# A change to a kernel

A Trainium2 kernel in raw Bass. Each change is traced through the code before it is run; then its result is given, and at the end why.

## The inputs

From the reference program:

~~~python
D_MODEL = 1024
BATCH = 1
SEQ = 512
DEPTH = 1
EPS = 1e-6
N_MOD = 6
CONV_WIDTH = D_MODEL
CONV_KERNEL = 31
MLSTM_HEADS = 4
MLSTM_HEAD_DIM = D_MODEL // MLSTM_HEADS
MLSTM_WIDTH = MLSTM_HEADS * MLSTM_HEAD_DIM
QK_CONV = 4
CHUNK = 64
D_FF = ((8 * D_MODEL + 3 * 256 - 1) // (3 * 256)) * 256
N_GLU = 2 * CONV_WIDTH
N_QK = 2 * MLSTM_WIDTH
N_V = MLSTM_WIDTH
N_O = MLSTM_WIDTH
N_IF = 2 * MLSTM_HEADS
N_MERGE = 2 * D_MODEL
N_IN = N_GLU + N_QK + N_V + N_O + N_IF + N_MERGE
IN_SPLITS = (N_GLU, N_GLU + N_QK, N_GLU + N_QK + N_V, N_GLU + N_QK + N_V + N_O,
             N_GLU + N_QK + N_V + N_O + N_IF)
F_BIAS_OFFSET = N_GLU + N_QK + N_V + N_O + MLSTM_HEADS
DEPTH_2 = 2
N_MIXERS = 3
BLOCK = 128
ROPE_THETA = 500000.0
ROPE_FRAC = 4
NEG_INF = -1e30
A_HEADS = 8
A_QK_DIM = 128
A_ROPE_DIM = A_QK_DIM // ROPE_FRAC
A_NOPE_DIM = A_QK_DIM - A_ROPE_DIM
A_V_DIM = 128
A_KV_RANK = 256
IDX_HEADS = 16
IDX_DIM = 64
TOPK_MAX = 256
B_HEADS = 16
B_KV_HEADS = 4
B_WINDOW = 128
def setup_inputs(seed=0):
    out = dict(first_inputs(seed))
    for name, value in second_inputs(seed + 1).items():
        if name != "x":
            out[name + "_2"] = value
    return out
def setup_inputs(seed=0):
    import zlib
    import numpy as np
    out = dict(_drawn_inputs(seed))
    spreads = {}
    factors = {'conv_dw_b': 5.385,
     'conv_ln_b': 8.0,
     'b_conv_pw': 5.262,
     'qk_conv_b': 8.0,
     'mlstm_norm_g': 3.018,
     'g_mem_2': 8.0,
     'g_final_2': 8.7,
     'a_kv_norm_2': 8.0,
     'b_sinks_2': 30.759,
     'f_conv_b_2': 17.639,
     'g_ffn_2': 8.0}
    for name, (base, spread) in spreads.items():
        noise = np.random.default_rng([zlib.crc32(name.encode()), seed]).standard_normal(out[name].shape)
        drawn = base * np.exp(spread * noise) if base else spread * noise
        out[name] = __import__('jax').numpy.asarray(drawn.astype(out[name].dtype))
    for name, factor in factors.items():
        out[name] = (out[name] * factor).astype(out[name].dtype)
    return out
~~~

## The kernel

This version passes the check below. Parts that the changes do not touch are left out, as marked.

~~~python
from contextlib import ExitStack
import concourse.bass as bass
import concourse.mybir as mybir
import numpy as np
F32 = mybir.dt.float32
F32R = mybir.dt.float32r
I32 = mybir.dt.int32
ACT = mybir.ActivationFunctionType
ALU = mybir.AluOpType
AX = mybir.AxisListType.X
P = 128
T = 512
TB = T // P
D = 1024
DT = D // P
# ... lines 16 to 48 left out
    first, loaded, split, before, n, count = {}, {}, [], [], 0, [0, 0]
    for name, jobs in STAGES:
        first[name] = n
# ... lines 52 to 58 left out
FIRST, LOADED, JOB_SPLIT, SPLITS_BEFORE = job_table()
# ... lines 60 to 138 left out
class Steps:
    def __init__(self, eng, sem):
        self.eng, self.sem, self.base, self.n = eng, sem, 0, 0
    def did(self, ins):
        ins.then_inc(self.sem, 1)
        self.n += 1
    def settle(self, but=0):
        if not isinstance(self.base, int) or self.n > but:
            self.eng.wait_ge(self.sem, self.base + self.n - but)
# ... lines 148 to 153 left out
def build(nc, io):
    ctx = ExitStack()
    with ctx:
# ... lines 157 to 206 left out
        v_bias = trig[:, 2:4, :].rearrange("p a b -> p (a b)")
# ... lines 208 to 225 left out
        w_split = [split_region(f"w_split{p}", 2, DT * 2 * P) for p in range(2)]
# ... lines 227 to 237 left out
        RING = 4
# ... lines 239 to 266 left out
        banks = [ctx.enter_context(nc.psum_tensor(f"bank{i}", [P, T], F32)) for i in range(8)]
        weights_in = [sem("weights_in0"), sem("weights_in1")]
# ... lines 269 to 271 left out
        hi_ready = [sem("hi_ready0"), sem("hi_ready1")]
        lo_ready = [sem("lo_ready0"), sem("lo_ready1")]
        product_done = [sem("product_done0"), sem("product_done1")]
        bank_free = [sem("bank_free0"), sem("bank_free1")]
        act_steps, dve_steps, pool_steps = sem("act_steps"), sem("dve_steps"), sem("pool_steps")
        S = {n: sem(n) for n in (
            "start_ready mix_square0 mix_square1 rows_inverse rows_spread half_upper half_lower rows_ready "
            "mem_square mem_ready x_in ada_rows_done ada_rows_copied ada_first_done ada_begun ada_summed ada_copied ada_cols_done "
            "gates_zero gate_cum gate_ready cols_in cons_in consts_in pos_in vbias_in vbias_sums mem_in out_written pads_zero silu_c_ready modg_ready angle_ready "
            "square_ready square_used root_ready norm_ready norm_scaled norm_hi hid_hi_ready hid_ready sig_ready qk_raw conv4_begun conv4_ready conv_begun conv_taken "
            "softplus_ready g_turned decay_ready g_cols_ready nm_ready em_ready "
# ... lines 283 to 299 left out
        def slot(p, kc, n):
            return wslots[:, p * SLOT:p * SLOT + kc * n].rearrange("p (c n) -> p c n", n=n)
        JOBS = dict(STAGES)
        SIZE = {name: (OUT_K * P if name in ("a_out", "b_out") else DT * 2 * P) for name in SPLIT}
# ... lines 304 to 306 left out
        def pairs(eng, name, first=0, end=None):
# ... lines 308 to 316 left out
        def one(name, j):
            n = FIRST[name] + j
            return n % 2, n // 2
# ... lines 320 to 358 left out
        def norm_split(act, name, shift=None, first=0, end=DT):
            for c in range(first, end):
                n = SPLIT_TILES_BEFORE[name] + c
                act.wait_ge(S["norm_scaled"], n + 1)
# ... lines 363 to 395 left out
        def late_dve(dve, steps, norm, name, gate=None):
# ... lines 397 to 414 left out
            for j in range(DT):
# ... lines 416 to 418 left out
                dve.wait_ge(product_done[p], use + 1)
# ... lines 420 to 429 left out
                nc.vector.scalar_tensor_tensor(out=h_split[1][:, j, :], in0=bank, scalar=late_gain(norm, j), in1=h_split[0][:, j, :].bitcast(F32),
                                               op0=ALU.mult, op1=ALU.subtract).then_inc(S["late_ready"], 1)
# ... lines 432 to 453 left out
        def norm_dve(dve, steps, name, src, dst, gain, shift=None):
# ... lines 455 to 471 left out
        def norm_dve_split(dve, steps, name, src, gain, shift=None):
# ... lines 473 to 476 left out
            def scaled(c):
                if c >= 2:
                    dve.wait_ge(S["norm_ready"], TILES_BEFORE[name] + c - 1)
                nc.vector.scalar_tensor_tensor(out=banks[6 + c % 2][:], in0=src[:, c, :], scalar=gain(c), in1=root(name)[:],
                                               op0=ALU.mult, op1=ALU.mult).then_inc(S["norm_scaled"], 1)
            def lower(c):
                n = SPLIT_TILES_BEFORE[name] + c
                dve.wait_ge(S["norm_scaled"], n + 1)
# ... lines 485 to 544 left out
        def _(sp):
            w_in = io["w_in"].rearrange("(c p) n -> p c n", p=P)
            sp.dma_start(cols[:], io["columns"]).then_inc(S["cols_in"], 16)
            sp.dma_start(cons[:, 0:EARLY_CONSTS], io["constants"][:, 0:EARLY_CONSTS]).then_inc(S["cons_in"], 16)
            def fetch(name, kc, width, pieces, i, u, p):
                for lo, hi, src in pieces:
                    sp.dma_start(slot(p, kc, width)[:, :, lo:hi], src[:, :, 2 * i + u, :]).then_inc(weights_in[p], 16)
            def load(name, kc, width, pieces, also=None):
# ... lines 553 to 561 left out
                for i, u, p, use in pairs(sp, name, first):
                    if split:
                        sp.wait_ge(lo_ready[p], SPLITS_BEFORE[n0 + u] + i)
                    else:
                        sp.wait_ge(product_done[p], use)
# ... lines 567 to 569 left out
            def slot_free(n):
                p = n % 2
                before = slot_before(n)
                if JOB_SPLIT[before]:
                    sp.wait_ge(lo_ready[p], SPLITS_BEFORE[n])
                else:
                    sp.wait_ge(product_done[p], before // 2 + 1)
            def cut(w, lo, hi, n):
                return w[:, :, lo:hi].rearrange("p c (j n) -> p c j n", n=n)
            def load_one(name, j, kc, width, pieces):
                p, use = one(name, j)
                slot_free(FIRST[name] + j)
                for lo, hi, src in pieces:
                    sp.dma_start(slot(p, kc, width)[:, :, lo:hi], src).then_inc(weights_in[p], 16)
# ... lines 584 to 590 left out
            def load_glu(j):
# ... lines 592 to 594 left out
                sp.dma_start(slot(p, 1, DT * 2 * P)[:, 0, :], io["w_glu"][j]).then_inc(weights_in[p], 16)
            for half in range(2):
                sp.dma_start(xT[:, 4 * half:4 * half + 4, :].rearrange("p a b -> p (a b)"),
                             io["x"][:, 4 * T * half:4 * T * (half + 1)]).then_inc(x_first_in[half], 16)
            for c in range(DT):
                sp.dma_start(ada_first[c], io["w_ada_first"][c]).then_inc(ada_first_in[c], 16)
# ... lines 601 to 603 left out
            sp.dma_start(cons[:, EARLY_CONSTS:], io["constants"][:, EARLY_CONSTS:]).then_inc(S["consts_in"], 16)
# ... lines 605 to 616 left out
            sp.dma_start(memT, io["mem"].rearrange("(c p) t -> p c t", p=P)).then_inc(S["mem_in"], 16)
            sp.wait_ge(S["num_ready"], HEADS)
            sp.dma_start(pos_int, io["positions"]).then_inc(S["pos_in"], 16)
            load("conv_pw", DT, 2 * P, [(0, 2 * P, cut(io["w_conv_pw"][0].rearrange("(c p) n -> p c n", p=P), 0, D, 2 * P))])
            load("mix_out", DT, 2 * P, [(0, 2 * P, cut(io["w_out"][0].rearrange("(c p) n -> p c n", p=P), 0, D, 2 * P))])
            def load_mem(k):
# ... lines 623 to 626 left out
                sp.dma_start(mem_weights[k], io["w_mem_kv_2"][k].rearrange("(c p) n -> p c n", p=P)).then_inc(S["mem_weights_in"], 16)
# ... lines 628 to 645 left out
            for c in range(2):
                sp.dma_start(slot(p, 2, D).rearrange("p c (h n) -> p c h n", n=P)[:, c, :, 32:P], uk[:, c]).then_inc(weights_in[p], 16)
# ... lines 648 to 658 left out
            for c in range(LAST_POOL, DT):
                sp.wait_ge(S["norm_ready"], TILES_BEFORE["last"] + c - LAST_POOL + 1)
                sp.dma_start(io["out"].rearrange("(c p) t -> p c t", p=P)[:, c, :], xT[:, c, :]).then_inc(S["out_written"], 16)
            sp.wait_ge(S["out_written"], 16 * DT)
        @block.tensor
        def _(pe):
            def job(p, kc, width, rhs, tiles):
# ... lines 666 to 670 left out
                last.then_inc(product_done[p], 1)
            def product(name, kc, width, rhs, tiles=2, norm=None):
                def turn(i, u, p, use):
                    pe.wait_ge(weights_in[p], weights_of(name, u, i))
# ... lines 675 to 697 left out
            def split_job(p, kc, width, rhs, waits, tiles=2, split=None, between=(), late=None):
# ... lines 699 to 712 left out
                last.then_inc(product_done[p], 1)
            def split_product(name, kc, width, rhs, waits, tiles=2, also=None, norm=None, split=None):
                def turn(i, u, p, use):
                    pe.wait_ge(lo_ready[p], SPLITS_BEFORE[FIRST[name] + u] + i + 1)
# ... lines 717 to 721 left out
            def late_product(name, norm, late=True):
                for i, u, p, use in turn_of(name, 0):
                    pe.wait_ge(lo_ready[p], SPLITS_BEFORE[FIRST[name] + u] + 1)
                    pe.wait_ge(bank_free[p], use + 1)
                    split_job(p, DT, 2 * P, h_parts, ("late_ready", LATE_TILES[norm]) if u == 0 else None, late=norm if late and u == 0 else None)
                for i, u, p, use in pairs(pe, name, 1):
                    pe.wait_ge(lo_ready[p], SPLITS_BEFORE[FIRST[name] + u] + i + 1)
                    pe.wait_ge(bank_free[p], use + 1)
                    split_job(p, DT, 2 * P, h_parts, None)
            def start_split(name, j):
                p, use = one(name, j)
                pe.wait_ge(lo_ready[p], SPLITS_BEFORE[FIRST[name] + j] + 1)
                pe.wait_ge(bank_free[p], use + 1)
                return p
            def start_one(name, j):
                p, use = one(name, j)
                pe.wait_ge(weights_in[p], LOADED[FIRST[name] + j])
                pe.wait_ge(bank_free[p], use + 1)
                return p
            def product_one(name, j, kc, sizes, rhs, width=T):
                p = start_one(name, j)
                w = slot(p, kc, sum(sizes))
# ... lines 744 to 748 left out
                last.then_inc(product_done[p], 1)
            h_parts = lambda c, part: h_split[part][:, c, :]
# ... lines 751 to 775 left out
            def shift_scale(c):
# ... lines 777 to 786 left out
                last.then_inc(S["ada_rows_done"], 1)
            def to_columns(c):
                pe.wait_ge(S["ada_rows_copied"], c + 1)
                if c:
                    pe.wait_ge(S["norm_scaled"], c)
# ... lines 792 to 795 left out
            def start_next(name, j):
                p, use = one(name, j)
                pe.wait_ge(lo_ready[p], SPLITS_BEFORE[FIRST[name] + j] + 1)
# ... lines 799 to 804 left out
                    last = nc.tensor.matmul(banks[7][:, at:at + 1], ada_sums[:, m * P:(m + 1) * P], con("one", 1), start=True, stop=True)
                last.then_inc(S["ada_cols_done"], 1)
            p, use = one("glu", 0)
            w = [w_split[p][:, part, :].rearrange("p (c n) -> p c n", n=2 * P) for part in range(2)]
            def first_part(c, m):
                if (c, m) == (0, 0):
                    pe.wait_ge(S["half_lower"], 1)
                    pe.wait_ge(bank_free[p], use + 1)
                if (c, m) == (DT // 2, 0):
                    pe.wait_ge(lo_ready[p], SPLITS_BEFORE[FIRST["glu"]] + 1)
                if m == 0:
                    pe.wait_ge(S["norm_ready"], c + 1)
                for wp, hp in ((0, 0), (0, 1), (1, 0)):
                    last = nc.tensor.matmul(banks[2 * p + m][:], w[wp][:, c, m * P:(m + 1) * P], h_parts(c, hp),
# ... lines 819 to 824 stand in the diff
                if c < 2:
                    keep_clock(2, P)
                if c == 0:
                    pe.wait_ge(S["pads_zero"], 1)
# ... lines 829 to 854 stand in the diff
                    modulation((j - 3) // 2)
            for j in range(8):
                split_job(start_next("qk", j), DT, 2 * P, h_parts, None)
                if j % 2:
                    modulation((j + 5) // 2)
            split_job(start_next("gates", 0), DT, P, h_parts, None, tiles=1)
            for j in range(4):
# ... lines 862 to 864 left out
                else:
                    pe.wait_ge(S["half_lower"], 3)
                    pe.wait_ge(bank_free[p], use + 1)
                w = [w_split[p][:, part, :].rearrange("p (c n) -> p c n", n=2 * P) for part in range(2)]
                for b in range(TB):
                    for c in range(DT):
                        if (j, b, c) == (0, 0, DT // 2):
                            pe.wait_ge(lo_ready[p], SPLITS_BEFORE[FIRST["v"]] + 1)
                        for hp, wp in ((0, 0), (0, 1), (1, 0)):
                            last = nc.tensor.matmul(banks[2 * p + b // 2][:, (b % 2) * 2 * P:(b % 2 + 1) * 2 * P],
                                                    h_split[hp][:, c, b * P:(b + 1) * P], w[wp][:, c, :],
                                                    start=(c == 0 and wp + hp == 0), stop=(c == DT - 1 and hp == 1))
                last.then_inc(product_done[p], 1)
# ... lines 878 to 887 left out
            def tile_product(k, between=None):
                name, j, m = ("o", "merge_mlstm")[k // 8], k % 8 // 2, k % 2
                p, use = one(name, j)
                if m == 0:
                    pe.wait_ge(lo_ready[p], SPLITS_BEFORE[FIRST[name] + j] + 1)
                if k >= 2:
                    pe.wait_ge(S["tile_free"], k - 1)
                w = [w_split[p][:, part, :].rearrange("p (c n) -> p c n", n=2 * P) for part in range(2)]
                for c in range(DT):
                    for wp, hp in ((0, 0), (0, 1), (1, 0)):
                        last = nc.tensor.matmul(banks[m][:], w[wp][:, c, m * P:(m + 1) * P], h_parts(c, hp),
                                                start=(c == 0 and wp + hp == 0), stop=(c == DT - 1 and wp == 1))
                    if between and c == between[0]:
                        between[1]()
                last.then_inc(product_done[p] if m else S["tile_done"], 1)
# ... lines 903 to 928 left out
                        nc.tensor.matmul(banks[6][32 * q:32 * q + 32, 0:P], con("one", 32), probs_t[:, j, q * P:(q + 1) * P],
                                         start=(j == 0), stop=(j == q))
# ... lines 931 to 990 left out
            def memory_kv(name, k, between=None):
                pe.wait_ge(S["mem_weights_in"], 16 * (k + 1))
                pe.wait_ge(S["mem_ready"], DT)
                for j in range(2):
# ... lines 995 to 1004 left out
                    last.then_inc(product_done[p], 1)
# ... lines 1006 to 1067 left out
            def heads_part(name, j, k):
                p, use = one(name, j)
                before = GROUPS_BEFORE[k] // TB
                pe.wait_ge(lo_ready[p], SPLITS_BEFORE[FIRST[name] + j] + 1)
                pe.wait_ge(bank_free[p], use + 1)
                w = [w_split_out[p][:, part, :].rearrange("p (c n) -> p c n", n=P) for part in range(2)]
                for c in range(OUT_K):
# ... lines 1075 to 1078 left out
                    if c == OUT_K - 1:
                        last.then_inc(product_done[p], 1)
                    yield c
            def output(name, k, fill):
# ... lines 1083 to 1094 left out
                for i, u, p, use in pairs(pe, name, 1):
                    pe.wait_ge(lo_ready[p], SPLITS_BEFORE[FIRST[name] + u] + i + 1)
# ... lines 1097 to 1145 left out
            for i in range(2 * DT * 3):
                m, c = divmod(i // 3, DT)
                wp, hp = ((0, 0), (0, 1), (1, 0))[i % 3]
                last = nc.tensor.matmul(banks[2 * p + m][:], w[wp][:, c, m * P:(m + 1) * P], h_parts(c, hp),
                                        start=(c == 0 and wp + hp == 0), stop=(c == DT - 1 and wp == 1))
                if i == 2 * DT * 3 - 1:
                    last.then_inc(product_done[p], 1)
# ... lines 1153 to 1164 left out
            for hd in range(A_HEADS):
# ... lines 1166 to 1169 left out
                for c in range(2):
                    last = nc.tensor.matmul(k_bank(hd)[:], slot(p, 2, D)[:, c, hd * P:(hd + 1) * P], kv_low[:, c, :], start=(c == 0), stop=(c == 1))
                last.then_inc(S["k_made"] if hd < A_HEADS - 1 else product_done[p], 1)
# ... lines 1173 to 1175 left out
            for n in range(2 * TB):
# ... lines 1177 to 1181 left out
                for c in range(2):
                    last = nc.tensor.matmul(banks[6 + n % 2][:], kv_low[:, c, b * P:(b + 1) * P],
                                            slot(p, 2, D)[:, c, half * T:(half + 1) * T], start=(c == 0), stop=(c == 1))
                last.then_inc(S["v_made"] if n < 2 * TB - 1 else product_done[p], 1)
# ... lines 1186 to 1196 left out
                last = nc.tensor.matmul(banks[4][:, b:b + 1], rstd[0:1, b * P:(b + 1) * P], con("one", 1, 1), start=True, stop=True)
            last.then_inc(S["late_cols"], 1)
            split_job(start_split("b_k", 0), DT, 2 * P, h_parts, None)
# ... lines 1200 to 1210 left out
            w = [w_split[p][:, part, :].rearrange("p (c n) -> p c n", n=2 * P) for part in range(2)]
            for b in range(TB):
                for c in range(DT):
                    for hp, wp in ((0, 0), (0, 1), (1, 0)):
                        last = nc.tensor.matmul(banks[2 * p + b // 2][:, (b % 2) * 2 * P:(b % 2 + 1) * 2 * P],
                                                h_split[hp][:, c, b * P:(b + 1) * P], w[wp][:, c, :],
                                                start=(c == 0 and wp + hp == 0), stop=(c == DT - 1 and hp == 1))
                    if c % 4 == 3 and b * 2 + c // 4 < 7:
                        partners.pop(0)()
            last.then_inc(product_done[p], 1)
            p = start_split("b_qmem", 0)
            mem_part = [w_split[p][:, part, :].rearrange("p (c n) -> p c n", n=2 * P) for part in range(2)]
            between = partners + dups
            def mem_queries(k):
                m, c = divmod(k, DT)
                for wp, hp in ((0, 0), (0, 1), (1, 0)):
                    last = nc.tensor.matmul(banks[2 * p + m][:], mem_part[wp][:, c, m * P:(m + 1) * P], h_parts(c, hp),
                                            start=(c == 0 and wp + hp == 0), stop=(c == DT - 1 and wp == 1))
                if k == 2 * DT - 1:
                    last.then_inc(product_done[p], 1)
# ... lines 1231 to 1244 left out
                    nc.tensor.matmul(banks[7][:], con("one"), trig[:, 0, :], start=True, stop=True)
# ... lines 1246 to 1261 left out
        def _(act):
# ... lines 1263 to 1270 left out
            nc.scalar.activation(small[:, 112:113], con("eps", 1), ACT.Sqrt)
            for c in range(0, DT, 2):
                if c % 4 == 0:
                    act.wait_ge(x_first_in[c // 4], 16)
                if c >= 2:
                    act.wait_ge(S["square_used"], c - 1)
# ... lines 1277 to 1283 stand in the diff
                if n >= 2:
                    act.wait_ge(product_done[p], slot_before(n) // 2 + 1)
                nc.scalar.activation(split_of(JOB_STAGE[n], p)[:, 0, 0:size], slot(p, 1, size)[:, 0, :], ACT.Copy).then_inc(hi_ready[p], 1)
            def split_first(name, u):
                split_job(FIRST[name] + u)
            def split_after(name, j, take):
                n = slot_after(FIRST[name] + j)
# ... lines 1291 to 1293 left out
            def split_ahead(name, take=None, last_first=False):
                turns = JOBS[name] // 2
                for i, u, p, use in pairs(act, name, 0, turns - 1):
                    if name in SPLIT:
                        size = SIZE[name]
                        act.wait_ge(weights_in[p], weights_of(name, u, i + 1))
                        act.wait_ge(product_done[p], use + 1)
                        nc.scalar.activation(split_of(name, p)[:, 0, 0:size], slot(p, 1, size)[:, 0, :], ACT.Copy).then_inc(hi_ready[p], 1)
# ... lines 1302 to 1323 left out
            w_ada = io["w_ada"].rearrange("(c p) n -> p c n", p=P)
            def load_ada(k):
                act.dma_start(ada_ring[k % 2], w_ada[:, :, k * T:(k + 1) * T]).then_inc(ada_in[k % 2], 16)
            def take_rows(c):
                act.wait_ge(S["ada_rows_done"], c + 1)
                if c >= 2:
                    act.wait_ge(S["ada_first_done"], c - 1)
# ... lines 1331 to 1340 stand in the diff
                p, use = one(name, j)
                act.wait_ge(weights_in[p], LOADED[n])
                if n >= 2:
# ... lines 1344 to 1350 stand in the diff
            for hd in range(HEADS):
                nc.scalar.activation(ada_sums[:, 0:2 * P], v_bias[:, hd * 2 * P:(hd + 1) * 2 * P], ACT.Copy,
                                     scale=-1.0 / (2 * P), accum_out=small[:, 80 + hd:81 + hd]).then_inc(S["vbias_sums"], 1)
                act.wait_ge(S["vbias_sums"], hd + 1)
            def begin_ada(k):
                act.wait_ge(ada_in[k % 2], 16 * (k // 2 + 1))
                if k:
# ... lines 1358 to 1369 left out
            def begin_conv(pair):
                for c in (2 * pair, 2 * pair + 1):
                    p, use = one("glu", c)
# ... lines 1373 to 1383 left out
            def started(name, j):
# ... lines 1385 to 1389 left out
                else:
                    act.wait_ge(product_done[p], use + 1)
# ... lines 1392 to 1394 left out
            for j in range(8):
                p = started("glu", j)
# ... lines 1397 to 1403 left out
            for j in range(8):
                if j < 7:
                    p = started("qk", j)
                else:
                    p, use = one("qk", j)
                    act.wait_ge(product_done[p], use + 1)
# ... lines 1410 to 1417 left out
                if j == 7:
                    split_halves("v", 0)
# ... lines 1420 to 1436 left out
            steps.settle()
            steps.did(nc.scalar.activation(soft, soft, ACT.Exp, scale=-1.0))
            steps.settle()
            nc.scalar.activation(soft, soft, ACT.Ln, bias=1.0).then_inc(S["softplus_ready"], 1)
            for j in range(4):
                if j < 3:
                    p = started("v", j)
                else:
                    p, use = one("v", j)
                    act.wait_ge(product_done[p], use + 1)
# ... lines 1447 to 1458 left out
            def take_tile(k):
                name, j, m = ("o", "merge_mlstm")[k // 8], k % 8 // 2, k % 2
                if m:
                    p, use = one(name, j)
                    act.wait_ge(product_done[p], use + 1)
# ... lines 1464 to 1549 left out
            act.dma_start(xT[:].rearrange("p a b -> p (a b)"), io["x"]).then_inc(S["x_in"], 16)
# ... lines 1551 to 1554 left out
            def ffn(k):
                for half, (t0, tiles) in enumerate(HALVES):
                    def take(i, u, p, use):
                        n = FT * k + t0 + 2 * i + u
                        act.wait_ge(product_done[p], use + 1)
# ... lines 1560 to 1573 left out
                if k == 2:
# ... lines 1575 to 1581 left out
                    for c in range(LAST_POOL):
                        act.wait_ge(S["pool_tiles"], DT + A_HEADS + c + 1)
                        act.dma_start(io["out"].rearrange("(c p) t -> p c t", p=P)[:, c, :], xT[:, c, :]).then_inc(S["out_written"], 16)
# ... lines 1585 to 1601 left out
            def out_of_job(name, j, parts):
                p, use = one(name, j)
                act.wait_ge(product_done[p], use + 1)
# ... lines 1605 to 1613 left out
            def take_tiles(dst):
                def take(i, u, p, use):
                    act.wait_ge(product_done[p], use + 1)
# ... lines 1617 to 1620 left out
            def attend(k, output):
                g0, groups = GROUPS_BEFORE[k], ATTENTION[k] + ATTENTION[k + 1]
                def exps(g):
# ... lines 1624 to 1630 left out
                    for e, (lo, w) in enumerate(heads):
                        part = probs[:, n % RING, lo:lo + w + with_sink]
# ... lines 1633 to 1684 left out
            for hd in range(A_HEADS):
                if hd < A_HEADS - 1:
                    act.wait_ge(S["k_made"], hd + 1)
                else:
                    act.wait_ge(product_done[p], use + 1)
# ... lines 1690 to 1692 left out
            for n in range(2 * TB):
# ... lines 1694 to 1696 left out
                else:
                    act.wait_ge(product_done[p], use + 1)
# ... lines 1699 to 1714 left out
            act.wait_ge(product_done[p], use + 1)
# ... lines 1716 to 1727 left out
        def _(dve):
# ... lines 1729 to 1739 left out
            steps.settle()
# ... lines 1741 to 1753 left out
            def first_lower(c):
                dve.wait_ge(S["norm_hi"], c + 1)
                dve.wait_ge(S["norm_scaled"], c + 1)
                nc.vector.scalar_tensor_tensor(out=h_split[1][:, c, :], in0=banks[6 + c % 2][:], scalar=mod[:, c:c + 1],
                                               in1=h_split[0][:, c, :].bitcast(F32), op0=ALU.add, op1=ALU.subtract).then_inc(S["norm_ready"], 1)
            for c in range(DT):
                dve.wait_ge(S["ada_first_done"], c + 1)
                steps.settle()
                steps.did(nc.vector.tensor_tensor(mod[:, c:c + 1], banks[2][:, 2 * c:2 * c + 1], col("b_ada", c), ALU.add))
                steps.did(nc.vector.scalar_tensor_tensor(out=modg[:, 0, c:c + 1], in0=banks[2][:, 2 * c + 1:2 * c + 2], scalar=scale_bias[:, c:c + 1],
                                                         in1=col("norm_mix_g", c), op0=ALU.add, op1=ALU.mult))
                steps.settle()
                if c == 0:
                    dve.wait_ge(S["rows_spread"], 1)
                if c >= 2:
# ... lines 1769 to 1777 stand in the diff
                for c in range(first, end):
                    if c > 1:
                        steps.settle()
                    ins = nc.vector.scalar_tensor_tensor(out=banks[6][:], in0=ada_ring[k % 2][:, c, :], scalar=silu_c[:, c:c + 1],
                                                         in1=banks[6][:], op0=ALU.mult, op1=ALU.add)
                    if c < DT - 1:
# ... lines 1784 to 1788 left out
            def conv_taps(first, end):
                for s in range(first, end):
# ... lines 1791 to 1795 left out
                    else:
                        steps.settle(1 if s > first and r < PAIR - 1 else 0)
# ... lines 1798 to 1809 left out
            for hd in range(HEADS):
                part = v_bias[:, hd * 2 * P:(hd + 1) * 2 * P]
                steps.did(nc.vector.tensor_scalar(part, part, vb[:, hd:hd + 1], None, ALU.add))
            for j in range(8):
                p, use = one("glu", j)
# ... lines 1815 to 1819 left out
            for j in range(8):
                p, use = one("qk", j)
                for k in range(QW - 1):
                    for m in range(2):
# ... lines 1824 to 1826 left out
                        else:
                            steps.settle(0 if (k, m) == (QW - 2, 1) else 1)
# ... lines 1829 to 1837 left out
            def gate_rows():
# ... lines 1839 to 1842 left out
                steps.settle()
# ... lines 1844 to 1847 left out
                steps.settle()
                steps.did(nc.vector.tensor_tensor(logf, logf, soft, ALU.subtract))
                steps.settle()
                nc.vector.tensor_tensor_scan(cum_f, ones_row, logf, 0.0, ALU.mult, ALU.add).then_inc(S["gate_cum"], 1)
                dve.wait_ge(S["gate_cum"], 1)
                nc.vector.tensor_tensor(g_row, g_row, cum_f, ALU.subtract).then_inc(S["gate_ready"], 1)
                dve.wait_ge(S["gate_ready"], 1)
                steps.did(nc.vector.tensor_tensor_scan(neg_m, g_row, g_row, 0.0, ALU.max, ALU.max))
                steps.settle()
                steps.did(nc.vector.scalar_tensor_tensor(out=em_row, in0=cum_f, scalar=-1.0, in1=neg_m, op0=ALU.mult, op1=ALU.subtract))
                steps.settle()
                nc.vector.tensor_scalar(em_row, em_row, LARGEST_LOG, None, ALU.min).then_inc(S["nm_ready"], 1)
                nc.vector.tensor_scalar(neg_m, neg_m, -1.0, None, ALU.mult).then_inc(S["nm_ready"], 1)
            for j in range(4):
                p, use = one("v", j)
                means = small[:, 64 + TB * j:64 + TB * (j + 1)]
                for b in range(TB):
                    dve.wait_ge(S["v_sums_ready"], TB * j + TB // 2 * (b // 2 + 1))
                    last = nc.vector.scalar_tensor_tensor(out=v_tok[:, b, j * 2 * P:(j + 1) * 2 * P],
                                                          in0=banks[2 * p + b // 2][:, (b % 2) * 2 * P:(b % 2 + 1) * 2 * P], scalar=means[:, b:b + 1],
                                                          in1=v_bias[:, j * 2 * P:(j + 1) * 2 * P], op0=ALU.add, op1=ALU.add)
# ... lines 1869 to 1942 left out
            for c in range(DT):
                nc.vector.tensor_tensor(conv(c), conv(c), banks[4][:], ALU.subtract).then_inc(S["ln_dev"], 1)
# ... lines 1945 to 1951 left out
            for c in range(DT):
                dve.wait_ge(S["conv_hi_ready"], c + 1)
                nc.vector.tensor_tensor(conv_split[1][:, c, :], conv(c), conv_split[0][:, c, :].bitcast(F32),
                                        ALU.subtract).then_inc(S["conv_lo_ready"], 1)
# ... lines 1956 to 1975 left out
            for j in range(4):
                p, use = one("conv_pw", j)
                dve.wait_ge(product_done[p], use + 1)
# ... lines 1979 to 1987 left out
                for m in range(2):
                    out, t = banks[2 * p + m][:], 2 * j + m
                    dve.wait_ge(S["mixed_hi_ready"], t + 1)
                    nc.vector.tensor_tensor(mixed_split[1][:, t, :], out, mixed_split[0][:, t, :].bitcast(F32),
                                            ALU.subtract).then_inc(S["mixed_lo_ready"], 1)
# ... lines 1993 to 2003 left out
            def residual(name, tiles, gate=None, norm=None):
                def turn(i, u, p, use):
                    dve.wait_ge(product_done[p], use + 1)
# ... lines 2007 to 2042 left out
            def hidden(n, t, tiles, p, use):
# ... lines 2044 to 2046 left out
                nc.vector.tensor_tensor(hid[1][:, 0:tiles, :][:, t, :], banks[2 * p][:], hid[0][:, 0:tiles, :][:, t, :].bitcast(F32),
                                        ALU.subtract).then_inc(S["hid_ready"], 1)
# ... lines 2049 to 2065 left out
            def scaled_job(name, j, parts):
                p, use = one(name, j)
                dve.wait_ge(product_done[p], use + 1)
# ... lines 2069 to 2094 left out
            def attend(k, early=None):
# ... lines 2096 to 2123 left out
                def weights(g):
                    n = g0 + g
                    steps.settle()
                    for e, (lo, w) in enumerate(groups[g]["heads"]):
                        part = probs[:, n % RING, lo:lo + w]
                        last = nc.vector.tensor_scalar(part, part, stat(n, e), None, ALU.mult)
                    last.then_inc(S["at_probs"], 1)
                def lower(g):
# ... lines 2132 to 2134 left out
                    nc.vector.tensor_tensor(out, unit_bank(n // TB)[:], upper.bitcast(F32), ALU.subtract).then_inc(S["at_low"], 1)
# ... lines 2136 to 2148 left out
            def ffn(k):
                for half, (t0, tiles) in enumerate(HALVES):
                    w3, _ = conv3_of(k, t0, tiles)
                    for i, u, p, use in pairs(dve, f"ffn{k}_up{half}"):
# ... lines 2153 to 2156 left out
                        dve.wait_ge(product_done[p], use + 1)
# ... lines 2158 to 2211 left out
            for b in range(1, TB):
# ... lines 2213 to 2215 left out
                steps.settle()
                steps.did(nc.vector.tensor_tensor(diagonal, diagonal, con("after_fill"), ALU.add))
                for k in range(TOPK // 8):
# ... lines 2219 to 2221 left out
                    steps.settle()
                    steps.did(nc.vector.max(small[:, 96:104], left))
                    steps.settle()
                    steps.did(nc.vector.match_replace(left, small[:, 96:104], left, CHOSEN))
                steps.settle()
                steps.did(nc.vector.tensor_scalar(left, left, CHOSEN, None, ALU.is_equal))
                steps.settle()
                steps.did(nc.vector.tensor_scalar(left, left, -1.0, -NEG, ALU.add, ALU.mult))
            steps.settle()
# ... lines 2231 to 2250 left out
        def _(pool):
            steps = Steps(pool, pool_steps)
            def lower_weights(name, p, before, pieces=1):
                size, part = SIZE[name], split_of(name, p)
                pool.wait_ge(hi_ready[p], before + 1)
                for k in range(pieces):
                    cols_of = slice(k * size // pieces, (k + 1) * size // pieces)
                    last = nc.gpsimd.tensor_tensor(part[:, 1, cols_of], slot(p, 1, size)[:, 0, cols_of], part[:, 0, cols_of].bitcast(F32),
                                                   ALU.subtract)
                last.then_inc(lo_ready[p], 1)
            def split_weights(*names, first=0):
                for name in names:
                    if first == "turn":
                        for i, u, p, use in turn_of(name, 0):
                            lower_weights(name, p, SPLITS_BEFORE[FIRST[name] + u])
                    elif JOBS[name] > 2:
                        for i, u, p, use in pairs(pool, name, first):
                            lower_weights(name, p, SPLITS_BEFORE[FIRST[name] + u] + i)
                    else:
                        for n in range(FIRST[name], FIRST[name] + JOBS[name]):
                            lower_weights(name, n % 2, SPLITS_BEFORE[n])
            def ffn(k):
                split_weights(*(name for name, _ in ffn_stages(k)))
            def lower_job(name, j, pieces=1):
                n = FIRST[name] + j
                lower_weights(name, n % 2, SPLITS_BEFORE[n], pieces)
            def lower_halves(name, j, nth):
                p, size = one(name, j)[0], SIZE[name]
                pool.wait_ge(S["half_upper"], nth)
                half = size // 2
                raw = slot(p, 1, size)[:, 0, :]
                nc.gpsimd.tensor_tensor(w_split[p][:, 1, 0:half], raw[:, 0:half], w_split[p][:, 0, 0:half].bitcast(F32),
                                        ALU.subtract).then_inc(S["half_lower"], 1)
                pool.wait_ge(hi_ready[p], SPLITS_BEFORE[FIRST[name] + j] + 1)
                nc.gpsimd.tensor_tensor(w_split[p][:, 1, half:size], raw[:, half:size], w_split[p][:, 0, half:size].bitcast(F32),
                                        ALU.subtract).then_inc(lo_ready[p], 1)
            steps.did(nc.gpsimd.memset(quarter[:], 0.0))
            steps.settle()
            for q in range(4):
                last = nc.gpsimd.memset(quarter[32 * q:32 * q + 1, q * P:(q + 1) * P], 1.0)
                if q < 3:
                    steps.did(last)
# ... lines 2293 to 2310 stand in the diff
                lower_job("glu", j)
            for j in range(7):
                lower_job("qk", j)
            p, use = one("gates", 0)
            pool.wait_ge(lo_ready[p], SPLITS_BEFORE[FIRST["gates"]])
# ... lines 2316 to 2322 stand in the diff
                lower_job("o", j)
            def gated(hd):
                for t in (2 * hd, 2 * hd + 1):
                    pool.wait_ge(S["hm_ready"], t + 1)
                    nc.gpsimd.tensor_tensor(qk[:, t, QW - 1:], qk[:, t, QW - 1:], o_gate[:, t, :], ALU.mult).then_inc(S["pool_tiles"], 1)
            for j in range(4):
                lower_job("merge_mlstm", j)
# ... lines 2330 to 2371 left out
            pool.wait_ge(lo_ready[p], SPLITS_BEFORE[FIRST["a_uk"]])
            nc.gpsimd.memset(slot(p, 2, D).rearrange("p c (h n) -> p c h n", n=P)[:, :, :, 0:32], 0.0).then_inc(S["uk_pad_zero"], 1)
# ... lines 2374 to 2402 left out
def kernel(**inputs):
# ... lines 2404 to 2430 left out
    feeds = {
        "w_ada_first": shift_scale.reshape(DT, P, -1), "w_ada": w_ada[:, 2 * D:], "w_glu": w_glu.reshape(DT, P, -1), "w_in": w_in[:, 2 * D:],
        "columns": columns, "constants": constants(), "x": by_rows(a["x"][0].T).reshape(P, -1), "v_bias": np.broadcast_to(b_in[None, 4 * D:5 * D], (P, D)),
# ... lines 2434 to 2440 left out
    io = {k: nc.dram_tensor(f"in_{k}", v.shape, mybir.dt.from_np(v.dtype), kind="ExternalInput").ap() for k, v in feeds.items()}
    io["out"] = nc.dram_tensor("out", (D, T), F32, kind="ExternalOutput").ap()
# ... lines 2443 to 2445 left out
~~~

## The check

Each version is built for the chip and then run in the instruction-level simulator with its race detector on. The run must end, and the outputs must be finite and agree with the reference within bounds. A version can fail by a data race, a semaphore race, a deadlock, NaN or inf, wrong values, a read of memory that it has not written, or a refusal by the build. The simulator fills memory that was never written with NaN and refuses most reads of bytes that still belong to an earlier tile.

## Change 1, to the kernel above

~~~diff
--- before.py
+++ after.py
@@ -819,6 +819,20 @@
                                             start=(c == 0 and wp + hp == 0), stop=(c == DT - 1 and wp == 1))
                 if (c, m) == (DT - 1, 1):
                     last.then_inc(product_done[p], 1)
+            p2, use2 = one("glu", 1)
+            w2 = [w_split[p2][:, part, :].rearrange("p (c n) -> p c n", n=2 * P) for part in range(2)]
+            def second_part(c):
+                if c == 0:
+                    pe.wait_ge(bank_free[p2], use2 + 1)
+                    pe.wait_ge(S["half_lower"], 2)
+                if c == DT // 2:
+                    pe.wait_ge(lo_ready[p2], SPLITS_BEFORE[FIRST["glu"] + 1] + 1)
+                for m in range(2):
+                    for wp, hp in ((0, 0), (0, 1), (1, 0)):
+                        last = nc.tensor.matmul(banks[2 * p2 + m][:], w2[wp][:, c, m * P:(m + 1) * P], h_parts(c, hp),
+                                                start=(c == 0 and wp + hp == 0), stop=(c == DT - 1 and wp == 1))
+                if c == DT - 1:
+                    last.then_inc(product_done[p2], 1)
             for c in range(DT + 2):
                 if c < DT:
                     shift_scale(c)
@@ -829,26 +843,17 @@
                     pe.wait_ge(S["rows_inverse"], 1)
                     spread_rows(banks[5], rstd, P).then_inc(S["rows_spread"], 1)
                 if c >= 2:
-                    first_part(c - 2, 0)
+                    first_part(c - 2, 1)
                 if c < DT:
                     to_columns(c)
                 if c == 0:
                     keep_clock(5)
-                if c >= 2:
-                    first_part(c - 2, 1)
-            p, use = one("glu", 1)
-            pe.wait_ge(bank_free[p], use + 1)
-            w = [w_split[p][:, part, :].rearrange("p (c n) -> p c n", n=2 * P) for part in range(2)]
-            for c in range(DT):
-                if c == 0:
-                    pe.wait_ge(S["half_lower"], 2)
-                if c == DT // 2:
-                    pe.wait_ge(lo_ready[p], SPLITS_BEFORE[FIRST["glu"] + 1] + 1)
-                for m in range(2):
-                    for wp, hp in ((0, 0), (0, 1), (1, 0)):
-                        last = nc.tensor.matmul(banks[2 * p + m][:], w[wp][:, c, m * P:(m + 1) * P], h_parts(c, hp),
-                                                start=(c == 0 and wp + hp == 0), stop=(c == DT - 1 and wp == 1))
-            last.then_inc(product_done[p], 1)
+                if c == DT:
+                    second_part(0)
+                if 1 <= c <= DT:
+                    first_part(c - 1, 0)
+            for c in range(1, DT):
+                second_part(c)
             for j in range(2, 8):
                 split_job(start_next("glu", j), DT, 2 * P, h_parts, None)
                 if j >= 3 and j % 2:
@@ -1277,7 +1282,6 @@
                 nc.scalar.activation(square[:, 0, :], xT[:, c, :], ACT.Square).then_inc(S["mix_square0"], 1)
             act.wait_ge(S["square_used"], DT)
             nc.scalar.activation(rstd[:, 0:P], banks[4][:, 0:P], ACT.Sqrt, bias=con("eps", 1)).then_inc(S["root_ready"], 1)
-            act.dma_start(v_bias, io["v_bias"]).then_inc(S["vbias_in"], 16)
             def split_job(n):
                 p, size = n % 2, SIZE[JOB_STAGE[n]]
                 act.wait_ge(weights_in[p], LOADED[n])
@@ -1331,10 +1335,10 @@
                 nc.scalar.activation(ada_rows[:, c % 2, :], banks[3][:, 0:2 * P], ACT.Copy).then_inc(S["ada_rows_copied"], 1)
             take_rows(0)
             norm_split(act, "mix", lambda c: mod[:, c:c + 1], 0, 1)
-            take_rows(1)
             for c in range(1, DT):
-                if c + 1 < DT:
-                    take_rows(c + 1)
+                take_rows(c)
+                if c == 5:
+                    act.dma_start(v_bias, io["v_bias"]).then_inc(S["vbias_in"], 16)
                 norm_split(act, "mix", lambda c: mod[:, c:c + 1], c, c + 1)
             def split_halves(name, j):
                 n, size = FIRST[name] + j, SIZE[name]
@@ -1344,7 +1348,6 @@
                     act.wait_ge(product_done[p], slot_before(n) // 2 + 1)
                 for lo, ready in ((0, S["half_upper"]), (size // 2, hi_ready[p])):
                     nc.scalar.activation(w_split[p][:, 0, lo:lo + size // 2], slot(p, 1, size)[:, 0, lo:lo + size // 2], ACT.Copy).then_inc(ready, 1)
-            split_halves("glu", 1)
             load_ada(0)
             load_ada(1)
             act.wait_ge(S["vbias_in"], 16)
@@ -1769,9 +1772,7 @@
                     dve.wait_ge(S["norm_ready"], c - 1)
                 nc.vector.scalar_tensor_tensor(out=banks[6 + c % 2][:], in0=xT[:, c, :], scalar=modg[:, 0, c:c + 1], in1=banks[5][:],
                                                op0=ALU.mult, op1=ALU.mult).then_inc(S["norm_scaled"], 1)
-                if c:
-                    first_lower(c - 1)
-            first_lower(DT - 1)
+                first_lower(c)
             def ada_sum(k, first, end):
                 if first == 1:
                     dve.wait_ge(S["ada_begun"], k + 1)
@@ -2293,18 +2294,19 @@
             last.then_inc(S["pads_zero"], 1)
             steps.settle()
             pool.wait_ge(S["pads_zero"], 1)
-            pool.wait_ge(weights_in[0], LOADED[0])
-            raw, size = slot(0, 1, DT * 2 * P)[:, 0, :], DT * 2 * P
+            size = DT * 2 * P
             first, second = slice(0, size // 2), slice(size // 2, size)
-            steps.did(nc.gpsimd.tensor_copy(w_split[0][:, 0, first], raw[:, first]))
-            steps.settle()
-            nc.gpsimd.tensor_tensor(w_split[0][:, 1, first], raw[:, first], w_split[0][:, 0, first].bitcast(F32),
-                                    ALU.subtract).then_inc(S["half_lower"], 1)
-            nc.gpsimd.tensor_copy(w_split[0][:, 0, second], raw[:, second]).then_inc(hi_ready[0], 1)
-            pool.wait_ge(hi_ready[0], 1)
-            nc.gpsimd.tensor_tensor(w_split[0][:, 1, second], raw[:, second], w_split[0][:, 0, second].bitcast(F32),
-                                    ALU.subtract).then_inc(lo_ready[0], 1)
-            lower_halves("glu", 1, 1)
+            for p in range(2):
+                pool.wait_ge(weights_in[p], LOADED[p])
+                raw = slot(p, 1, size)[:, 0, :]
+                steps.did(nc.gpsimd.tensor_copy(w_split[p][:, 0, first], raw[:, first]))
+                steps.settle()
+                nc.gpsimd.tensor_tensor(w_split[p][:, 1, first], raw[:, first], w_split[p][:, 0, first].bitcast(F32),
+                                        ALU.subtract).then_inc(S["half_lower"], 1)
+                nc.gpsimd.tensor_copy(w_split[p][:, 0, second], raw[:, second]).then_inc(hi_ready[p], 1)
+                pool.wait_ge(hi_ready[p], 1)
+                nc.gpsimd.tensor_tensor(w_split[p][:, 1, second], raw[:, second], w_split[p][:, 0, second].bitcast(F32),
+                                        ALU.subtract).then_inc(lo_ready[p], 1)
             nc.gpsimd.memset(a_pad[:, :, 0:KW - 1], 0.0).then_inc(S["pads_zero"], 1)
             nc.gpsimd.memset(qk[:, :, 0:QW - 1], 0.0).then_inc(S["pads_zero"], 1)
             for j in range(2, 8):
@@ -2316,7 +2318,7 @@
             nc.gpsimd.memset(slot(p, DT, P), 0.0).then_inc(S["gates_zero"], 1)
             lower_job("qk", 7)
             lower_job("gates", 0)
-            lower_halves("v", 0, 2)
+            lower_halves("v", 0, 1)
             for j in range(1, 4):
                 lower_job("v", j)
             for j in range(4):
~~~

### Trace

1. The hunks in order.
- PE, before the loop: adds `second_part(c)` for glu job 1 (`p2`, `w2`, banks `2 * p2 + m`, `bank_free`, `half_lower`, `lo_ready`, `product_done`).
- PE loop: `first_part(c - 2, 1)` moves ahead of `to_columns(c)`, `first_part(c - 1, 0)` comes one trip earlier, `second_part(0)` sits at `c == DT`, and the rest of job 1 follows the loop.
- ACT: the `v_bias` DMA moves to trip 5, `take_rows` loses its one-tile lead, and `split_halves("glu", 1)` goes.
- DVE: `first_lower(c)` directly follows the scaling of tile c (banks 6 and 7).
- Pool: jobs 0 and 1 are both split wholly on Pool (`w_split`, `hi_ready`, `half_lower`, `lo_ready`). The v call takes count 1 of `half_upper`.

2. PE order by hand, DT = 8, c = 0..9.
- c=0: shift_scale(0), spread_rows, to_columns(0).
- c=1: shift_scale(1), to_columns(1), first_part(0,0).
- c=2: shift_scale(2), first_part(0,1), to_columns(2), first_part(1,0).
- c=5: first_part(3,1), to_columns(5), first_part(4,0).
- c=7: shift_scale(7), first_part(5,1), to_columns(7), first_part(6,0).
- c=8: first_part(6,1), second_part(0), first_part(7,0).
- c=9: first_part(7,1), with the `product_done[0]` increment.

Each (c,1) follows its (c,0), which holds the `norm_ready` wait. The `lo_ready` wait at (4,0) precedes (4,1). Start is c=0 and stop is c=7 in banks 0 and 1. The closures `p` and `w` are not rebound before the loop ends, since job 1 uses `p2` and `w2`. Job 0 is complete.

3. Can the closer coupling form a cycle? In trip c, PE waits `norm_ready >= c` at first_part(c-1,0). That comes from `first_lower(c - 1)` on DVE, which needs `norm_hi` c and `norm_scaled` c. `norm_scaled` c needs `ada_first_done` c, from to_columns(c-1), issued one trip earlier. ACT reaches norm_split(c-1) after take_rows(c-1), which needs shift_scale(c-1), also earlier.
- First trip: to_columns(1) waits `ada_rows_copied >= 2` and `norm_scaled >= 1`. ACT does take_rows(0), norm_split(0) (needs `norm_scaled` 1), then take_rows(1). DVE produces `norm_scaled` 1 from to_columns(0) and `rows_spread`.
- Last: DVE tile 7 needs to_columns(7), which precedes every wait for `norm_ready` 8.

No cycle appears in the printed waits. The inner lines of `shift_scale` are left out.

4. Banks 6 and 7 on DVE. Tile c writes bank 6+c%2 after `dve.wait_ge(S["norm_ready"], c - 1)`, so the lower part of tile c-2 has been taken, and that in turn waited for ACT's `norm_hi`. `first_lower(c)` waits `norm_scaled >= c + 1`, so its same-engine read has its semaphore. `mod[:, c]` was settled before the scaling. This closes.

5. Pool split.
- p=0: copy first half, settle, subtract, `half_lower`=1, copy second half, `hi_ready[0]`=1, wait, subtract, `lo_ready[0]`=1.
- p=1: the same, with `half_lower`=2, `hi_ready[1]`=1, `lo_ready[1]`=1.

PE waits for 2 before c=0 of job 1 and for `lo_ready[1]` at c=4. Could an ACT increment meet Pool's wait on `hi_ready[1]`? ACT's next split for p=1 waits `product_done[1]`, which needs `lo_ready[1]`, posted after Pool's wait. It cannot. Only v now posts `half_upper`, so `lower_halves("v", 0, 1)` is consistent and `half_lower` still reaches 3. SBUF copies on Pool are legal operands.

6. `v_bias` DMA. It is issued later than before, still ahead of `act.wait_ge(S["vbias_in"], 16)` and the reads that follow. Its target is `trig[:, 2:4]`. A later issue only adds ACT waits in front of it.

7. Banks of `second_part(0)`. The names `w_split[0]`, `LOADED[0]` and `hi_ready[0]` for glu 0 give p2 = 1, use2 = 0, so the banks are 2 and 3. Both serve the modulation chain: ACT copies `banks[3][:, 0:2 * P]` in take_rows, and DVE reads `banks[2][:, 2 * c:2 * c + 1]` and `banks[2][:, 2 * c + 1:2 * c + 2]`. Is each last reader finished?
- Bank 3: the last reader is take_rows(7), which posts `ada_rows_copied` = 8, and to_columns(7) waits for 8. PE queued second_part(0) behind that wait. Closed.
- Bank 2: the last reader is DVE in trip 7, columns 14 and 15, after `dve.wait_ge(S["ada_first_done"], 8)`.

8. What orders second_part(0) after that DVE read? PE waits after to_columns(7) are `norm_ready >= 7` (first_part(6,0)), `bank_free[1] >= 1` and `half_lower >= 2`. `norm_ready` 7 is posted by `first_lower(6)`, which DVE issues before its trip 7. `norm_scaled` 7, awaited in to_columns(7), is also trip 6. `half_lower` 2 comes from Pool, which reads nothing of bank 2. The wait that would cover it, `norm_ready` 8, is in first_part(7,0), now placed after second_part(0). In the old order first_part(7,0) came before all of job 1, so it covered the read.

9. Could `bank_free[1]` cover it? Its first increment is in left-out lines. The whole DVE loop from `first_lower` to the scaling is printed and posts no `bank_free`, and neither does `take_rows`. `bank_free[0] >= 1` must arrive for first_part(0,0) during the loop, which suggests an initial credit posted early. An increment posted after DVE's loop would close the gap, but no printed line shows one.

10. Consequence. The first matmul of second_part(0) has start=True and writes all 512 columns of bank 2, while DVE may still be reading columns 14 and 15. The Trainium skill's PSUM page says that a TensorE write and a VectorE read on one bank and quadrant at once are a collision even for different addresses, and asks for a semaphore by bank. Six matmuls of first_part(6,·) stand in between and probably let DVE finish in time, but they are no ordering.

11. Rest of job 1: second_part(1..7) follows first_part(7,1), so `norm_ready` 8 covers h_split. `product_done[1]` is posted once. Clean.

12. Weighing. Progress, counts and SBUF splits hold. The one gap is DVE's trip 7 read of bank 2 against PE's early start of job 1, unordered on the printed lines. Likely timing keeps the values right, so the race detector would be first to object. The remaining doubt is the unseen first increment of `bank_free[1]`. The forecast is a data race.

Verdict before the run: it fails with a data race (chance of passing: 27 in 100).

### Result

The version failed with a data race.

~~~text
PsumBankConflict: PSUM bank conflict (core 0): PE WRITE(bank2) and the earlier DVE READ(bank2) both use PSUM bank 2, partitions 0-31, and nothing orders them: the earlier instruction is DVE instruction #41 and engine PE is only synchronized with DVE instructions through #39.
Prior Instruction I-10303 : DVE TensorScalarPtr out=[dt.float32@modg_set+7:[[16, 128], [1, 1]]] in=[dt.float32@bank2_set+15:[[512, 128], [1, 1]], dt.float32@small_set+103:[[128, 128], [1, 1]], dt.float32@cols_set+63:[[747, 128], [1, 1]]] op0=AluOpType.add reverse0=False op1=AluOpType.mult reverse1=False apply_transpose=False is_tensor_scalar_addr=False is_scalar_tensor_tensor=True is_tensor_tensor_scan=False negate_second_output=False  update:S[dve_steps]++1
Current Instruction I-1127 :  PE Matmult wait:S[half_lower]>=2 out=[dt.float32@bank2_set:[[512, 128], [1, 512]]] in=[dt.float32r@h_hi_49_set:[[4096, 128], [1, 512]], dt.float32r@w_split1_52_set:[[4096, 128], [1, 128]]] start_tensor_calc=True stop_tensor_calc=False tile_size=(128, 128) tile_position=(0, 0) 
~~~

## Trying a fix

Steps 7, 8 and 10 found this fault: the DVE instruction #41 reads `bank2_set+15` into `modg_set+7`, trip 7's column 15, while the PE matmul waiting for `half_lower` 2 is `second_part(0)`. PE is synchronized with DVE only through #39, before that read.

~~~diff
--- before.py
+++ after.py
@@ -825,4 +825,5 @@
                 if c == 0:
                     pe.wait_ge(bank_free[p2], use2 + 1)
+                    pe.wait_ge(S["norm_scaled"], DT)
                     pe.wait_ge(S["half_lower"], 2)
                 if c == DT // 2:
~~~

Count 8 of `norm_scaled` comes from tile 7's scaling, which DVE issues after settling both reads of bank 2. It needs `to_columns(7)`, already issued, and nothing from `second_part(0)`, so no cycle appears. `first_part(7, 0)` keeps its later place. Later increments follow on DVE in order. Bank 3 is covered by `ada_rows_copied` 8. The remaining risk is a second fault in left-out lines, such as the reuse of banks 6 and 7. Chance of passing: 88 in 100.

The patched version failed with a data race.

~~~text
RaceCondition: Single-core race (core 0)
WRITE(arena) without proper synchronization with prior op READ(arena) which is PE instruction #46, but this WRITE is only synchronized with PE instructions through #0.
Prior Instruction I-949 :  PE Matmult wait:S[silu_c_ready]>=1 out=[dt.float32@bank3_set:[[512, 1], [1, 256]]] in=[dt.float32@arena_set:[[33436, 128], [1, 256]], dt.float32@silu_c_set:[[8, 128], [1, 1]]] start_tensor_calc=True stop_tensor_calc=False tile_size=(128, 32) tile_position=(0, 0) 
Current Instruction I-13934 :  PL Memset out=[dt.float32@arena_set:[[33436, 128], [542, 8], [1, 30]]] mode=Const constant=0  update:S[pads_zero]++1
~~~

### A second try, on top of the first

The first fault is gone, and one it hid now shows. Pool's memset of `a_pad` writes `arena` for `pads_zero` while PE #46, a matmul into bank 3 waiting for `silu_c_ready`, may still read it: likely a `shift_scale` reading `ada_first`, since Pool is synchronized only through #0. The removed call `lower_halves("glu", 1, 1)` waited for `half_upper` 1, which ACT posted after `take_rows(7)` and `norm_split` of tile 7, hence after `ada_rows_done` 8. The new loop over `p` waits only for weights and Pool's own counts. The repair must put both pad memsets behind those readers. `norm_ready` 8 does it: `first_lower(7)` follows ACT's `norm_hi` 8, DVE's tile 7 and PE's `to_columns(7)`. The `qk` memset had the same cover and regains it. Both splits stay ahead of the wait.

~~~diff
--- before.py
+++ after.py
@@ -2309,4 +2309,5 @@
                 nc.gpsimd.tensor_tensor(w_split[p][:, 1, second], raw[:, second], w_split[p][:, 0, second].bitcast(F32),
                                         ALU.subtract).then_inc(lo_ready[p], 1)
+            pool.wait_ge(S["norm_ready"], DT)
             nc.gpsimd.memset(a_pad[:, :, 0:KW - 1], 0.0).then_inc(S["pads_zero"], 1)
             nc.gpsimd.memset(qk[:, :, 0:QW - 1], 0.0).then_inc(S["pads_zero"], 1)
~~~

`norm_ready` 8 brings back every ACT, DVE and PE ordering that the removed wait gave the pads. Reaching it needs only `pads_zero` 1, `half_lower` 1 and `lo_ready[0]` 1 from Pool, all posted earlier, so no cycle appears. PE's second job needs Pool's p=1 counts, also posted before the wait. The risk left is another overlap in unseen regions, or a later increment of `norm_ready` that the race detector cannot order. Chance of passing: 87 in 100.

The patched version passed the check.

The run confirms both repairs together in the simulator; the patched version was not run on a chip. They cure both races but order more than the reported pairs need: `norm_scaled` 8 also waits for tile 7's scaling, and `norm_ready` 8 makes both pad memsets wait for ACT and DVE work beyond PE's reads. The naming of `shift_scale` and `ada_first` guessed at left-out lines. Only the `a_pad` memset was reported: whether the `qk` memset needs the wait rests on left-out lines too. Pool's splits keep their early place.

## Why change 1 failed

The Trainium skill's PSUM page gives the first rule: two engines may not use one bank and quadrant at once, and the hardware does not stall. Before the change, `first_part(7, 0)` came ahead of all of job 1, so its wait protected bank 2. A chip could raise `PSUM_COLLISION` with a wrong read, or lose column 15 before it is read.

The second rule is that engines run independently, as the Trainium skill's architecture page says: a write over memory that another engine still reads needs a semaphore path from that reader. `lower_halves("glu", 1, 1)` gave Pool such a path through ACT's `split_halves("glu", 1)`. Splitting job 1 wholly on Pool removed it, although the split itself did not need it. On a chip an early memset could put zeros in place of weights not yet read. Whether either pair overlaps in time on a chip was not run.

The trace in hindsight. Step 8 decided the first fault: it found that the wait covering DVE's trip 7 read now stands behind `second_part(0)`. The runs refute step 12's claim of "The one gap". Step 5 checked the counts of Pool's new split but not what the removed `half_upper` wait had ordered for the pad memsets that follow it.

Step 9 rested on left-out lines for the first `bank_free[1]` increment. The first result settles that doubt, since that semaphore did not order the read. Step 3 left `shift_scale` unseen; the patched version keeps the same loop order, so no deadlock lies there in the simulator. The remark in step 10 that DVE probably finishes in time is a guess about timing, not run.

To carry over. When a matmul job is moved ahead of another in PE's order, list the last access by another engine to each PSUM bank it writes and find a wait, before its first matmul into that bank, that cannot be satisfied until that access has completed. When a change removes a wait, check also every later instruction on that engine, and those that wait on its counts, not just the one the wait stood before: here the `a_pad` memset had relied on it.
